# Ordering of the first layer-0 FFN weight prefetch on the SP queue against the sample GDN state

A Trainium2 kernel in raw Bass, reviewed for correctness before it was run.

## The reference

~~~python
import math
import jax, jax.numpy as jnp
from jax import lax
import numpy as np
D_MODEL = 1024
BATCH = 1
SEQ = 1024
DEPTH = 2
DEC_BATCH = 8
DEC_SEQ = 1
PAST_LEN = 2048
PAGE_SIZE = 128
N_EVEN = (DEPTH + 1) // 2
N_ODD = DEPTH // 2
HA = 4
DA = D_MODEL // (4 * HA)
DVA = 2 * DA
HB = 4
DKB = D_MODEL // (2 * HB)
DVB = D_MODEL // (2 * HB)
C_QKV_B = 2 * HB * DKB + HB * DVB
GDN_CONV = 4
GDN_CHUNK = 64
D_CONV = D_MODEL
CONV_W = 31
D_FF = -(-8 * D_MODEL // (3 * 256)) * 256
NUM_BUCKETS = 32
MAX_DISTANCE = 128
QBLOCK = 128
RMS_EPS = 1e-6
LN_EPS = 1e-5
IN_SIZES = (HA * 2 * DA, HA * 2 * DA, HA * DVA, C_QKV_B, HB * DVB, HB, HB)
IN_COLS = sum(IN_SIZES)
IN_SPLITS = tuple(int(s) for s in np.cumsum(IN_SIZES)[:-1])
MIX_OUT = HA * DVA + HB * DVB
kernel_name = 'hybrid_diffattn_gdn_conformer_step'
def rms_norm(x, w, eps=RMS_EPS):
    xf = x.astype(jnp.float32)
    y = xf * lax.rsqrt(jnp.mean(xf * xf, axis=-1, keepdims=True) + eps)
    return (y * w.astype(jnp.float32)).astype(x.dtype)
def layer_norm(x, g, b, eps=LN_EPS):
    xf = x.astype(jnp.float32)
    mu = jnp.mean(xf, axis=-1, keepdims=True)
    xc = xf - mu
    var = jnp.mean(xc * xc, axis=-1, keepdims=True)
    y = xc * lax.rsqrt(var + eps) * g.astype(jnp.float32) + b.astype(jnp.float32)
    return y.astype(x.dtype)
def l2_norm(x):
    xf = x.astype(jnp.float32)
    return xf * lax.rsqrt(jnp.sum(xf * xf, axis=-1, keepdims=True) + 1e-6)
def swiglu(x, wg, wu, wd):
    return (jax.nn.silu(x @ wg) * (x @ wu)) @ wd
def causal_dwconv(x_ext, w):
    return lax.conv_general_dilated(
        x_ext, w[:, None, :], window_strides=(1,), padding='VALID',
        dimension_numbers=('NWC', 'WIO', 'NWC'), feature_group_count=x_ext.shape[-1])
def t5_bucket(q_pos, k_pos):
    n = jnp.maximum(q_pos[:, None] - k_pos[None, :], 0)
    max_exact = NUM_BUCKETS // 2
    nf = jnp.maximum(n, 1).astype(jnp.float32)
    large = max_exact + (jnp.log(nf / max_exact) / math.log(MAX_DISTANCE / max_exact)
                         * (NUM_BUCKETS - max_exact)).astype(jnp.int32)
    large = jnp.minimum(large, NUM_BUCKETS - 1)
    return jnp.where(n < max_exact, n, large)
def diff_attn_core(q, k, v, q_pos, k_pos, lam, rel_bias):
    bias = jnp.transpose(rel_bias[t5_bucket(q_pos, k_pos)], (2, 0, 1)).astype(jnp.float32)
    s = jnp.einsum('bqhmd,bkhmd->bhmqk', q, k, preferred_element_type=jnp.float32) * DA ** -0.5
    s = s + bias[None, :, None]
    s = jnp.where(k_pos[None, :] <= q_pos[:, None], s, -jnp.inf)
    p = jax.nn.softmax(s, axis=-1)
    a = p[:, :, 0] - lam * p[:, :, 1]
    return jnp.einsum('bhqk,bkhe->bqhe', a.astype(v.dtype), v)
def diff_attn_prompt(q, k, v, lam, rel_bias):
    B, T = q.shape[:2]
    nb = T // QBLOCK
    qb = jnp.moveaxis(q.reshape(B, nb, QBLOCK, HA, 2, DA), 1, 0)
    k_pos = jnp.arange(T)
    def block(args):
        q_blk, i = args
        q_pos = i * QBLOCK + jnp.arange(QBLOCK)
        return diff_attn_core(q_blk, k, v, q_pos, k_pos, lam, rel_bias)
    o = lax.map(block, (qb, jnp.arange(nb)))
    return jnp.moveaxis(o, 0, 1).reshape(B, T, HA, DVA)
def diff_attn_sample(q, k_new, v_new, k_pool, v_pool, page_table, lam, rel_bias):
    db, s = q.shape[:2]
    past = page_table.shape[1] * k_pool.shape[1]
    k_past = k_pool[page_table].reshape(db, past, HA, 2, DA)
    v_past = v_pool[page_table].reshape(db, past, HA, DVA)
    k = jnp.concatenate([k_past, k_new.astype(k_past.dtype)], axis=1)
    v = jnp.concatenate([v_past, v_new.astype(v_past.dtype)], axis=1)
    q_pos = past + jnp.arange(s)
    k_pos = jnp.arange(past + s)
    return diff_attn_core(q, k, v, q_pos, k_pos, lam, rel_bias)
def gated_delta_chunked(q, k, v, beta, g, s0):
    f32 = jnp.float32
    B, T, H, DK = q.shape
    DV = v.shape[-1]
    C = min(GDN_CHUNK, T)
    pad = (-T) % C
    n = (T + pad) // C
    def prep(x):
        x = jnp.pad(x.astype(f32), [(0, 0), (0, pad)] + [(0, 0)] * (x.ndim - 2))
        x = x.reshape((B, n, C) + x.shape[2:])
        return jnp.moveaxis(jnp.moveaxis(x, 3, 2), 1, 0)
    q = prep(q) * DK ** -0.5
    k, v, beta, g = prep(k), prep(v), prep(beta), prep(g)
    g = jnp.cumsum(g, axis=-1)
    idx = jnp.arange(C)
    incl = idx[:, None] >= idx[None, :]
    strict = idx[:, None] > idx[None, :]
    diff = g[..., :, None] - g[..., None, :]
    decay = jnp.where(incl, jnp.exp(jnp.where(incl, diff, 0.0)), 0.0)
    k_beta = k * beta[..., None]
    v_beta = v * beta[..., None]
    L = jnp.where(strict, jnp.einsum('...id,...jd->...ij', k_beta, k) * decay, 0.0)
    eye = jnp.eye(C, dtype=f32)
    t_inv = lax.linalg.triangular_solve(eye + L, jnp.broadcast_to(eye, L.shape),
                                        left_side=True, lower=True, unit_diagonal=True)
    u = t_inv @ v_beta
    w = t_inv @ (k_beta * jnp.exp(g)[..., None])
    attn = jnp.einsum('...id,...jd->...ij', q, k) * decay
    g_last = g[..., -1]
    k_dec = k * jnp.exp(g_last[..., None] - g)[..., None]
    q_dec = q * jnp.exp(g)[..., None]
    def step(S, xs):
        u_c, w_c, attn_c, q_c, k_c, gl = xs
        v_new = u_c - w_c @ S
        o = q_c @ S + attn_c @ v_new
        S = S * jnp.exp(gl)[..., None, None] + jnp.einsum('bhck,bhcv->bhkv', k_c, v_new)
        return S, o
    S, o = lax.scan(step, s0.astype(f32), (u, w, attn, q_dec, k_dec, g_last))
    o = jnp.moveaxis(jnp.moveaxis(o, 0, 1), 2, 3).reshape(B, n * C, H, DV)[:, :T]
    return o, S
def gated_deltanet(qkv, beta_in, a_in, z, conv_state, s0, conv_w, a_log, dt_bias, norm_w):
    B, T = qkv.shape[:2]
    x_ext = jnp.concatenate([conv_state.astype(qkv.dtype), qkv], axis=1)
    conv_new = x_ext[:, -(GDN_CONV - 1):]
    h = jax.nn.silu(causal_dwconv(x_ext, conv_w))
    q, k, v = jnp.split(h, [HB * DKB, 2 * HB * DKB], axis=-1)
    q = l2_norm(q.reshape(B, T, HB, DKB))
    k = l2_norm(k.reshape(B, T, HB, DKB))
    v = v.reshape(B, T, HB, DVB)
    beta = jax.nn.sigmoid(beta_in.astype(jnp.float32))
    g = -jnp.exp(a_log.astype(jnp.float32)) * jax.nn.softplus(
        a_in.astype(jnp.float32) + dt_bias.astype(jnp.float32))
    o, s_new = gated_delta_chunked(q, k, v, beta, g, s0)
    o = rms_norm(o, norm_w) * jax.nn.silu(z.reshape(B, T, HB, DVB).astype(jnp.float32))
    return o.reshape(B, T, HB * DVB).astype(qkv.dtype), conv_new, s_new.astype(qkv.dtype)
def conformer_conv(xn, buf, w_pw1, b_pw1, w_dw, b_dw, ln_g, ln_b, w_pw2, b_pw2):
    a, gate = jnp.split(xn @ w_pw1 + b_pw1, 2, axis=-1)
    h = a * jax.nn.sigmoid(gate)
    x_ext = jnp.concatenate([buf.astype(h.dtype), h], axis=1)
    buf_new = x_ext[:, -(CONV_W - 1):]
    h = causal_dwconv(x_ext, w_dw) + b_dw
    h = jax.nn.silu(layer_norm(h, ln_g, ln_b))
    return h @ w_pw2 + b_pw2, buf_new
def setup_inputs(seed: int = 0) -> dict:
    key = jax.random.key(seed)
    keys = iter(jax.random.split(key, 48))
    f32 = jnp.float32
    def normal(shape, scale):
        return jax.random.normal(next(keys), shape, f32) * scale
    def gain(shape):
        return 1.0 + normal(shape, 0.05)
    n_pages = PAST_LEN // PAGE_SIZE
    n_used = DEC_BATCH * n_pages
    n_pool = n_used + max(1, n_used // 4)
    page_table = jax.random.permutation(next(keys), n_pool)[:n_used].reshape(
        DEC_BATCH, n_pages).astype(jnp.int32)
    dt = jnp.exp(jax.random.uniform(next(keys), (N_EVEN, HB), f32, math.log(1e-3), math.log(1e-1)))
    a_log = jnp.log(jax.random.uniform(next(keys), (N_EVEN, HB), f32, 1.0, 16.0))
    return {
        'x_prompt': normal((BATCH, SEQ, D_MODEL), 1.0),
        'x_sample': normal((DEC_BATCH, DEC_SEQ, D_MODEL), 1.0),
        'cache_attn_k': normal((N_EVEN, n_pool, PAGE_SIZE, HA, 2 * DA), 1.0),
        'cache_attn_v': normal((N_EVEN, n_pool, PAGE_SIZE, HA, DVA), 1.0),
        'page_table': page_table,
        'state_gdn_conv': normal((N_EVEN, DEC_BATCH, GDN_CONV - 1, C_QKV_B), 1.0),
        'state_gdn_s': normal((N_EVEN, DEC_BATCH, HB, DKB, DVB), 0.3),
        'state_conv_buf': normal((N_ODD, DEC_BATCH, CONV_W - 1, D_CONV), 0.5),
        'norm_mix': gain((DEPTH, D_MODEL)),
        'norm_ffn': gain((DEPTH, D_MODEL)),
        'norm_final': gain((D_MODEL,)),
        'w_in': normal((N_EVEN, D_MODEL, IN_COLS), D_MODEL ** -0.5),
        'w_out': normal((N_EVEN, MIX_OUT, D_MODEL), MIX_OUT ** -0.5),
        'gdn_conv_w': normal((N_EVEN, GDN_CONV, C_QKV_B), GDN_CONV ** -0.5),
        'gdn_A_log': a_log,
        'gdn_dt_bias': dt + jnp.log(-jnp.expm1(-dt)),
        'gdn_norm_w': gain((N_EVEN, DVB)),
        'lam_q1': normal((N_EVEN, DA), 0.1),
        'lam_k1': normal((N_EVEN, DA), 0.1),
        'lam_q2': normal((N_EVEN, DA), 0.1),
        'lam_k2': normal((N_EVEN, DA), 0.1),
        'diff_subln_w': gain((N_EVEN, DVA)),
        'rel_bias': normal((NUM_BUCKETS, HA), 0.5),
        'conv_w_pw1': normal((N_ODD, D_MODEL, 2 * D_CONV), D_MODEL ** -0.5),
        'conv_b_pw1': normal((N_ODD, 2 * D_CONV), 0.02),
        'conv_w_dw': normal((N_ODD, CONV_W, D_CONV), CONV_W ** -0.5),
        'conv_b_dw': normal((N_ODD, D_CONV), 0.02),
        'conv_ln_g': gain((N_ODD, D_CONV)),
        'conv_ln_b': normal((N_ODD, D_CONV), 0.02),
        'conv_w_pw2': normal((N_ODD, D_CONV, D_MODEL), D_CONV ** -0.5),
        'conv_b_pw2': normal((N_ODD, D_MODEL), 0.02),
        'ffn_w_gate': normal((DEPTH, D_MODEL, D_FF), D_MODEL ** -0.5),
        'ffn_w_up': normal((DEPTH, D_MODEL, D_FF), D_MODEL ** -0.5),
        'ffn_w_down': normal((DEPTH, D_FF, D_MODEL), D_FF ** -0.5),
    }
def reference(x_prompt, x_sample, cache_attn_k, cache_attn_v, page_table,
              state_gdn_conv, state_gdn_s, state_conv_buf,
              norm_mix, norm_ffn, norm_final, w_in, w_out,
              gdn_conv_w, gdn_A_log, gdn_dt_bias, gdn_norm_w,
              lam_q1, lam_k1, lam_q2, lam_k2, diff_subln_w, rel_bias,
              conv_w_pw1, conv_b_pw1, conv_w_dw, conv_b_dw, conv_ln_g, conv_ln_b,
              conv_w_pw2, conv_b_pw2, ffn_w_gate, ffn_w_up, ffn_w_down):
    f32 = jnp.float32
    xp, xs = x_prompt, x_sample
    k_p, v_p, k_s, v_s = [], [], [], []
    gc_p, gc_s, gs_p, gs_s = [], [], [], []
    cb_p, cb_s = [], []
    for layer in range(DEPTH):
        if layer % 2 == 0:
            e = layer // 2
            lam_init = 0.8 - 0.6 * math.exp(-0.3 * layer)
            lam = (jnp.exp(jnp.sum(lam_q1[e].astype(f32) * lam_k1[e].astype(f32)))
                   - jnp.exp(jnp.sum(lam_q2[e].astype(f32) * lam_k2[e].astype(f32))) + lam_init)
            def mix_even(x, attend, conv_state, s0):
                B, T, _ = x.shape
                h = rms_norm(x, norm_mix[layer]) @ w_in[e]
                qa, ka, va, qkv_b, z_b, beta_b, a_b = jnp.split(h, IN_SPLITS, axis=-1)
                ka = ka.reshape(B, T, HA, 2, DA)
                va = va.reshape(B, T, HA, DVA)
                oa = attend(qa.reshape(B, T, HA, 2, DA), ka, va)
                oa = (rms_norm(oa, diff_subln_w[e], LN_EPS) * (1.0 - lam_init)).reshape(B, T, HA * DVA)
                ob, conv_new, s_new = gated_deltanet(qkv_b, beta_b, a_b, z_b, conv_state, s0,
                                                     gdn_conv_w[e], gdn_A_log[e], gdn_dt_bias[e],
                                                     gdn_norm_w[e])
                y = jnp.concatenate([oa.astype(x.dtype), ob], axis=-1) @ w_out[e]
                return x + y, ka.reshape(B, T, HA, 2 * DA), va, conv_new, s_new
            bp = xp.shape[0]
            xp, kr, vr, cn, sn = mix_even(
                xp, lambda q, k, v: diff_attn_prompt(q, k, v, lam, rel_bias),
                jnp.zeros((bp, GDN_CONV - 1, C_QKV_B), xp.dtype),
                jnp.zeros((bp, HB, DKB, DVB), f32))
            k_p.append(kr); v_p.append(vr); gc_p.append(cn); gs_p.append(sn)
            xs, kr, vr, cn, sn = mix_even(
                xs, lambda q, k, v: diff_attn_sample(q, k, v, cache_attn_k[e], cache_attn_v[e],
                                                     page_table, lam, rel_bias),
                state_gdn_conv[e], state_gdn_s[e])
            k_s.append(kr); v_s.append(vr); gc_s.append(cn); gs_s.append(sn)
        else:
            c = layer // 2
            def mix_odd(x, buf):
                y, buf_new = conformer_conv(rms_norm(x, norm_mix[layer]), buf,
                                            conv_w_pw1[c], conv_b_pw1[c], conv_w_dw[c], conv_b_dw[c],
                                            conv_ln_g[c], conv_ln_b[c], conv_w_pw2[c], conv_b_pw2[c])
                return x + y, buf_new
            xp, bn = mix_odd(xp, jnp.zeros((xp.shape[0], CONV_W - 1, D_CONV), xp.dtype))
            cb_p.append(bn)
            xs, bn = mix_odd(xs, state_conv_buf[c])
            cb_s.append(bn)
        xp = xp + swiglu(rms_norm(xp, norm_ffn[layer]), ffn_w_gate[layer], ffn_w_up[layer], ffn_w_down[layer])
        xs = xs + swiglu(rms_norm(xs, norm_ffn[layer]), ffn_w_gate[layer], ffn_w_up[layer], ffn_w_down[layer])
    y_prompt = rms_norm(xp, norm_final)
    y_sample = rms_norm(xs, norm_final)
    new_k_prompt = jnp.stack(k_p)
    new_v_prompt = jnp.stack(v_p)
    new_k_sample = jnp.stack(k_s)
    new_v_sample = jnp.stack(v_s)
    new_gdn_conv_prompt = jnp.stack(gc_p)
    new_gdn_conv_sample = jnp.stack(gc_s)
    new_gdn_s_prompt = jnp.stack(gs_p)
    new_gdn_s_sample = jnp.stack(gs_s)
    new_conv_buf_prompt = jnp.stack(cb_p)
    new_conv_buf_sample = jnp.stack(cb_s)
    return (y_prompt, y_sample, new_k_prompt, new_v_prompt, new_k_sample, new_v_sample,
            new_gdn_conv_prompt, new_gdn_conv_sample, new_gdn_s_prompt, new_gdn_s_sample,
            new_conv_buf_prompt, new_conv_buf_sample)
_drawn_inputs = setup_inputs
def setup_inputs(seed=0):
    import zlib
    import numpy as np
    out = dict(_drawn_inputs(seed))
    spreads = {}
    factors = {'lam_k1': 3.903,
     'lam_q2': 4.351,
     'lam_k2': 6.445,
     'conv_b_pw1': 2.677,
     'conv_b_dw': 3.207,
     'conv_ln_b': 6.053,
     'conv_b_pw2': 3.86}
    for name, (base, spread) in spreads.items():
        noise = np.random.default_rng([zlib.crc32(name.encode()), seed]).standard_normal(out[name].shape)
        drawn = base * np.exp(spread * noise) if base else spread * noise
        out[name] = __import__('jax').numpy.asarray(drawn.astype(out[name].dtype))
    for name, factor in factors.items():
        out[name] = (out[name] * factor).astype(out[name].dtype)
    return out
~~~

## The kernel before

This version failed with a data race:

~~~text
RaceCondition: Single-core race (core 0)
WRITE(big) without proper synchronization with prior op READ(big) which is PE instruction #2407, but this WRITE is only synchronized with PE instructions through #2388. The current op is SDMA packets on HWDGE queue of SP (qSPDynamicHW) engines 0,1,2,3,4,5,6,7,8,9,10,11,12,13,14,15 (#340 on engine 0).
Prior Instruction I-4505 :  PE Matmult wait:S[sst_add]>=8 out=[dt.float32@bank_set+2048:[[4096, 128], [1, 1]]] in=[dt.float32@small_set+388:[[512, 128], [1, 1]], dt.float32@big_set+17544:[[22704, 128], [1, 128]]] start_tensor_calc=True stop_tensor_calc=True tile_size=(128, 128) tile_position=(0, 0) 
Current Instruction I-1261 :  SP DMACopy wait:S[sst_in]>=32 out=[dt.float32@big_set+16752:[[22704, 128], [128, 8], [1, 128]]] in=[dt.float32@in_ffn_w_gate_set:[[2816, 128], [360448, 8], [1, 128]]] queue=qSPDynamicHW mode=Copy oob_is_err=True cce_op=AluOpType.bypass single_packet=False ant_dge_precooked=True  update:S[raw_in0]+=16
Prior Instruction Traceback:
  File
~~~

Parts that the change does not touch are left out, as marked.

~~~python
import math
from contextlib import ExitStack
import numpy as np
import concourse.bass as bass
from concourse import mybir
F32, I32, U8, F32R = mybir.dt.float32, mybir.dt.int32, mybir.dt.uint8, mybir.dt.float32r
ALU = mybir.AluOpType
ACT = mybir.ActivationFunctionType
AX = mybir.AxisListType
ds = bass.ds
P = 128
D = 1024
KD = D // P
T = 1024
NB = T // P
B = 8
TT = T + B
NCH = 3
CH = TT // NCH
H = 4
DA = 64
FF = 2816
KF = FF // P
SLAB = KF // 2
CW = 31
GW = 4
CQ = 1536
PAST = 2048
PG = 16
NBUCKET, MAXD = 32, 128
NEG = -1e30
LN_EPS = 1e-5
LAM0 = 0.8 - 0.6 * math.exp(-0.3 * 0)
LEVELS = 7
GL = T + CW - 1 + B
V_MIX0, V_MIX1, V_FFN0, V_FFN1, V_FIN, V_BA, V_BG, V_BDW, V_LG, V_LB, V_BPW2, V_WDW = range(12)
NV = V_WDW + CW
# ... lines 38 to 113 left out
def build(nc, a, o):
    with ExitStack() as ctx:
        def sb(name, shape, dt=F32):
            return ctx.enter_context(nc.sbuf_tensor(name, shape, dt))
        def sem(name):
            return ctx.enter_context(nc.semaphore(name))
        bank = ctx.enter_context(nc.psum_tensor("bank", [P, 8, 512], F32))
# ... lines 121 to 153 left out
        park = nc.dram_tensor("park", (P, KD * TT), F32, kind="Internal")
        brow = nc.dram_tensor("brow", (P, H, 384), F32, kind="Internal")
        decay_rows_out = nc.dram_tensor("decay_rows", (NB * H, P), F32, kind="Internal")
# ... lines 157 to 198 left out
        LN_EXP = "natural_log_exp_and_others"
# ... lines 200 to 310 left out
        CONSTS = 16 * (9 + 19)
        def setup_pe(pe):
# ... lines 313 to 328 left out
            R = B * (GW - 1)
# ... lines 330 to 484 left out
        GRP = [1, 2, 3, 4, 6, 8, 10, 12]
# ... lines 486 to 497 left out
        def att_pe(pe):
# ... lines 499 to 503 left out
            def scores(h, i):
                for m in range(2):
# ... lines 506 to 510 left out
                    L = (i + 1) * P
# ... lines 512 to 670 left out
        RAW = T + GW - 1 + B
# ... lines 672 to 688 left out
        QB_JOB = (1, 2, 6, 10, 14, 17, 21, 25)
        GATES_JOB, GCOL_JOB, ROWS_JOB, L2_JOB = 3, 9, 18, 9
        TURN_JOB, BMAX_JOB, SUM_JOB = 34, 35, 38
        X = B * 2 * H
# ... lines 693 to 703 left out
        NG = NB + B
# ... lines 705 to 708 left out
        CC = NB * H
# ... lines 710 to 1089 left out
        NL = LEVELS - 1
        LVH = NL // 2
# ... lines 1092 to 1106 left out
        PAGES = (13, 12, 12, 12, 11, 12, 11, 12, 7)
        G0 = B * PG - sum(PAGES)
        SAMPLE_AT = {1: 1, 2: 2, 4: 3, 5: 4, 6: 5, 8: 6}
        KK, VT, QK, KT = 1, 2, 3, 4
# ... lines 1111 to 1156 left out
        U = B * H
# ... lines 1158 to 1163 left out
        s_act = Marks(sem("sample_act"), s_egs=1, gn_copied=3, sa_log=1, sa_rstd=1, row_copied=1)
        sst_in, sst_mm, sst_add, so_full, s_done = (sem(x) for x in ("sst_in", "sst_mm", "sst_add", "so_full", "s_done"))
        x_back = sem("x_back")
        misc_out = sem("misc_out")
        STORES = 7
# ... lines 1169 to 1183 left out
        LN = L2 + 1
# ... lines 1185 to 1212 left out
        ON_BANK = (1, 0, 1, 0, 4, 6, 4, 6, 5, 4, 5, 4)
        g_out = Gemm(g_sems, 2, (8, 9, 10, 11))
        NJ = NCH * KD
# ... lines 1216 to 1728 left out
        def out_pe(pe):
# ... lines 1730 to 1772 left out
            def queries_samples():
                pe.wait_ge(sst_add, 8)
                for u in range(U):
                    mm = pe.matmul(bank[:, 4, u:u + 1], sst[:, u, :], s_q[:, u:u + 1], start=True, stop=True)
                mm.then_inc(so_full, 1)
            pe.wait_ge(vn_copied, NB)
            page_column(pe, B - 1, 5)
# ... lines 1780 to 1813 left out
            job_out(11)
            queries_samples()
            job_out(12)
            job_out(13)
            on_sum(pe, 8, 5)
            on_sum(pe, 9, 4)
            job_out(14)
            on_sum(pe, 10, 5)
            on_sum(pe, 11, 4)
            for J in range(15, 19):
                job_out(J)
            norm_mm(pe, f0.nn, 1)
            for J in range(19, NJ):
                job_out(J)
            w_rounds[1] += 2
        def out_act(act, f, cut):
            def ready(c, m):
                for par in range(2):
                    out_read(act, KD * c + 2 * m + par)
            def gn_copy(n):
                s_pe.wait(act, "gn_full", n + 1)
                act.activation(grow3[:, n, :], bank[0:GW - 1 + B, (4, 6, 7)[n], :], ACT.Copy).then_inc(s_act.sem, 1)
            s_dve.wait(act, "s_cols", 1)
            act.activation(s_eg, small[:, 320 + 32:384], ACT.Exp).then_inc(s_act.sem, 1)
            for q in range(H, 2 * H):
                on_square(act, q)
            for n in range(3):
                gn_copy(n)
            s_pe.wait(act, "sa_mm", 1)
            act.activation(s_arstd, bank[:, 5, 0:U], ACT.Ln, scale=1.0 / P, bias=1e-5).then_inc(s_act.sem, 1)
            s_act.wait(act, "sa_log", 1)
            act.activation(s_arstd, s_arstd, ACT.Exp, scale=-0.5).then_inc(s_act.sem, 1)
            for q in range(H, 2 * H - 1):
                on_root(act, q, ON_BANK[q])
            s_pe.wait(act, "row_full", 1)
            act.activation(srow, bank[0:U, 5, 0:2 * P], ACT.Copy).then_inc(s_act.sem, 1)
            on_root(act, 2 * H - 1, ON_BANK[2 * H - 1])
            norm_squares(act, f.nn, 0, x, ready)
            norm_root(act, f.nn, 0)
            stream_high(act, f, 0)
            for q in range(2 * H, 3 * H):
                on_square(act, q)
            for q in range(2 * H, 3 * H):
                on_root(act, q, ON_BANK[q])
            norm_squares(act, f.nn, 1, x, ready)
            norm_root(act, f.nn, 1)
            stream_high(act, f, 1)
            act.wait_ge(misc_out, 16 * 5)
            cut(0)
            cut(1)
            norm_squares(act, f.nn, 2, x, ready)
            norm_root(act, f.nn, 2)
            stream_high(act, f, 2)
        def out_dve(dve, step):
            def add(J):
                c, n = J // KD, J % KD
                g_out.wait_full(dve, J // 12, J % 12)
                dve.wait_ge(x_back, 16 * (c + 1))
                d = x[:, n, chunk(c)]
                dve.tensor_tensor(d, d, bank[:, J % 4, 0:CH], ALU.add).then_inc(g_out.free[J % 2], 1)
            def row_square():
                step(dve.tensor_tensor(s_att.rearrange("p (b h) -> p b h", b=B), ownw.rearrange("p (b h) -> p b h", b=B),
                                       sq[:, 2 * H:3 * H, :].rearrange("p h b -> p b h"), ALU.mult))
                dve.wait_ge(sacc_done, B)
                step(dve.tensor_tensor(s_att, s_att, sacc, ALU.add))
                dve.tensor_tensor(s_asq, s_att, s_att, ALU.mult).then_inc(s_dve.sem, 1)
            def row_mixed():
                s_act.wait(dve, "sa_rstd", 1)
                dve.scalar_tensor_tensor(mix[:, 0:H, T:TT].rearrange("p h b -> p b h"), s_att.rearrange("p (b h) -> p b h", b=B), hw[:, 0:1],
                                         s_arstd.rearrange("p (b h) -> p b h", b=B), ALU.mult, ALU.mult).then_inc(s_dve.sem, 1)
            def values_samples():
                s_pe.wait(dve, "ks_full", 1)
                s_act.wait(dve, "s_egs", 1)
                step(dve.tensor_tensor(s_vn, bank[:, 7, 0:U], s_eg, ALU.mult))
                step(dve.tensor_tensor(s_vn, s_v, s_vn, ALU.subtract))
                dve.tensor_tensor(s_vn, s_vn, s_beta, ALU.mult).then_inc(s_dve.sem, 1)
            def decay_state():
                step(dve.tensor_tensor(sst, sst, s_eg.unsqueeze(2).to_broadcast([P, U, P]), ALU.mult))
            def spread(j):
                if j == 0:
                    s_act.wait(dve, "row_copied", 1)
                if j >= 2:
                    dve.wait_ge(sst_mm, j - 1)
                dve.tensor_tensor(vbig[:, j % 2], ident[0:U, 4 * j:4 * j + 4].unsqueeze(2).to_broadcast([U, 4, P]),
                                  srow[:, 0:P].unsqueeze(1).to_broadcast([U, 4, P]), ALU.mult).then_inc(s_dve.sem, 1)
            def state_in(j):
                dve.wait_ge(sst_mm, j + 1)
                d = sst[:, 4 * j:4 * j + 4, :]
                dve.tensor_tensor(d, d, bank[:, 4 + j % 2, :].rearrange("p (u e) -> p u e", u=4), ALU.add).then_inc(sst_add, 1)
            page_column_in(dve, B - 1, 5)
            row_square()
            sample_columns(dve)
            add(0)
            add(1)
            add(2)
            row_mixed()
            on_scale(dve, 4)
            on_gate(dve, 4)
            add(3)
            values_samples()
            decay_state()
            on_scale(dve, 5)
            on_gate(dve, 5)
            add(4)
            on_scale(dve, 6)
            on_gate(dve, 6)
            spread(0)
            spread(1)
            add(5)
            on_scale(dve, 7)
            on_gate(dve, 7)
            add(6)
            state_in(0)
            spread(2)
            state_in(1)
            spread(3)
            add(7)
            state_in(2)
            spread(4)
            state_in(3)
            spread(5)
            norm_add(dve, f0.nn, 0)
            add(8)
            state_in(4)
            spread(6)
            state_in(5)
            spread(7)
            add(9)
            state_in(6)
            state_in(7)
            add(10)
            dve.wait_ge(misc_out, 16 * 5)
            norm_apply(dve, f0.nn, 0, x, x_scaled, V_FFN0)
            add(11)
            dve.wait_ge(so_full, 1)
            dve.tensor_copy(mix[:, H:2 * H, T:TT].rearrange("p h b -> p b h"), bank[:, 4, 0:U].rearrange("p (b h) -> p b h", b=B)).then_inc(s_done, 1)
            stream_low(dve, f0, 0)
            add(12)
            add(13)
            for q in (8, 9):
                on_scale(dve, q)
            for q in (8, 9):
                on_gate(dve, q)
            add(14)
            for q in (10, 11):
                on_scale(dve, q)
            for q in (10, 11):
                on_gate(dve, q)
            add(15)
            norm_add(dve, f0.nn, 1)
            add(16)
            add(17)
            add(18)
            norm_apply(dve, f0.nn, 1, x, x_scaled, V_FFN0)
            add(19)
            stream_low(dve, f0, 1)
            for J in range(20, NJ):
                add(J)
            norm_add(dve, f0.nn, 2)
            norm_apply(dve, f0.nn, 2, x, x_scaled, V_FFN0)
            stream_low(dve, f0, 2)
        class Ffn:
            UP, ROUND = 12, 12 + KD * NCH
            def __init__(self, layer, nn):
                self.layer, self.nn = layer, nn
                self.gemm = self.down = Gemm(g_sems, KF // 2, (self.ROUND - 1,) * 4)
                self.units0 = layer * 6 * (KF // 2)
                self.hid0 = layer * 6 * (KF // 2)
        HID = KD * TT
        SPL = HID + 4 * TT
        C1 = KD * (GL + TT)
        xh = rounded("xh", "res_a", 0, [P, KD, TT])
        xl = rounded("xl", "big", 0, [P, KD, TT])
        x_scaled = flat(0, KD, TT)
        hh = rounded("hh", "big", HID, [P, 2, TT])
        hl = rounded("hl", "big", HID + 2 * TT, [P, 2, TT])
        WQ = 3
        wflat = wring[:].rearrange("p s k n -> p (s k n)")
        raw_w = [wflat[:, r * D:(r + 1) * D] for r in range(WQ)]
        raw_first = [flat(C1, D), probs[:].rearrange("p b g x -> p (b g x)")]
        wh = [rounded(f"wh{u}", "big", SPL + (4 - u) * 2 * D, [P, D]) for u in range(5)] + [rounded("wh5", "wring", WQ * D, [P, D])]
        wl = [rounded(f"wl{u}", "big", SPL + (4 - u) * 2 * D + D, [P, D]) for u in range(5)] + [rounded("wl5", "wring", (WQ + 1) * D, [P, D])]
        raw_in = [sem(f"raw_in{r}") for r in range(WQ)]
        wh_done, w_cut = sem("wh_done"), sem("w_cut")
        xh_done, x_cut = sem("xh_done"), sem("x_cut")
        hid_cut = sem("hid_cut")
        f0 = Ffn(0, 1)
        def ffn_sp(sp, f, before):
            wg, wu, wd = (a[n][f.layer] for n in ("ffn_w_gate", "ffn_w_up", "ffn_w_down"))
            def load(i, u, dst):
                if u < 4:
                    src = cols((wg, wu)[u % 2], i * 2 + u // 2)
                    sp.dma_start(dst.rearrange("p (k n) -> p k n", k=KD), src).then_inc(raw_in[u % WQ], 16)
                else:
                    sp.dma_start(dst, wd[ds(i * (2 * P) + (u - 4) * P, P), :]).then_inc(raw_in[u % WQ], 16)
            if f.layer:
                before.wait_full(sp, 0, 0)
                sp.wait_ge(misc_out, 16 * STORES)
            else:
                sp.wait_ge(sst_in, 32)
            load(0, 0, raw_first[0])
            load(0, 1, raw_first[1])
            before.wait_full(sp, 1, 10 if f.layer else 6)
            load(0, 2, raw_w[2])
            load(0, 3, raw_w[0])
            load(0, 4, raw_w[1])
            sp.wait_ge(w_cut, f.units0 + 3)
            load(0, 5, raw_w[2])
            with sp.Fori(1, KF // 2) as i:
                for u in range(6):
                    sp.wait_ge(w_cut, i * 6 + (f.units0 + u - WQ + 1))
                    load(i, u, raw_w[u % WQ])
        def cut_products(pe, bank_out, terms, done):
            for n, (h, l, mh, ml) in enumerate(terms):
                pe.matmul(bank_out, h, mh, start=(n == 0), stop=False)
                pe.matmul(bank_out, h, ml, start=False, stop=False)
                mm = pe.matmul(bank_out, l, mh, start=False, stop=(n == len(terms) - 1))
            mm.then_inc(done, 1)
        def ffn_pe(pe, f, nxt):
            g = f.gemm
            def up(i, t, c, u, first=False):
                if first and t == u == 0:
                    pe.wait_ge(x_cut, NCH * f.layer + c + 1)
                if c == 0:
                    pe.wait_ge(w_cut, i * 6 + (f.units0 + 2 * t + u + 1))
                j, s = 6 * t + 2 * c + u, 2 * t + u
                g.wait_bank(pe, i, j)
                if first and f.layer == 0 and j < 4:
                    out_read(pe, NJ - 4 + j)
                cut_products(pe, bank[:, j % 6, 0:CH], [(wh[s][:, k * P:(k + 1) * P], wl[s][:, k * P:(k + 1) * P],
                             xh[:, k, chunk(c)], xl[:, k, chunk(c)]) for k in range(KD)], g.full)
            def down(i, c, n):
                if n == 0:
                    pe.wait_ge(hid_cut, i * 6 + (f.hid0 + 3 + NCH + c + 1))
                j = f.UP + KD * c + n
                g.wait_bank(pe, i, j)
                cut_products(pe, bank[:, j % 6, 0:CH], [(wh[4 + k][:, n * P:(n + 1) * P], wl[4 + k][:, n * P:(n + 1) * P],
                             hh[:, k, chunk(c)], hl[:, k, chunk(c)]) for k in range(2)], g.full)
            def body(i, first=False, last=False):
                for t in range(2):
                    for c in range(NCH):
                        for u in range(2):
                            up(i, t, c, u, first)
                            if first and t == c == u == 0:
                                norm_mm(pe, f.nn, 2)
                pe.wait_ge(w_cut, i * 6 + (f.units0 + 6))
                for c in range(NCH):
                    for n in range(KD):
                        down(i, c, n)
                        if last and c and n == 5:
                            norm_mm(pe, nxt, c - 1)
            body(0, first=True)
            with pe.Fori(1, g.rounds - 1) as i:
                body(i)
            body(g.rounds - 1, last=True)
        def ffn_act(act, f, before, nxt):
            def cut(i, u, raw=None):
                act.wait_ge(raw_in[u % WQ], i * 32 + 16 * (f.units0 // WQ + u // WQ + 1))
                act.activation(wh[u][:, :], raw_w[u % WQ] if raw is None else raw, ACT.Copy).then_inc(wh_done, 1)
            def gates(i, t):
                for c in range(NCH):
                    g.wait_full(act, i, 6 * t + 2 * c)
                    act.wait_ge(hid_cut, i * 6 + (f.hid0 + NCH * t + c + 1))
                    act.activation(tmp[:, c, :], bank[:, 2 * c, 0:CH], ACT.Silu).then_inc(g.free[0], 1)
            g = f.gemm
            if f.layer:
                bridge_act(act, before, f, lambda u: cut(0, u, raw_first[u]))
            else:
                out_act(act, f, lambda u: cut(0, u, raw_first[u]))
            act.wait_ge(w_cut, f.units0 + 1)
            cut(0, 2)
            cut(0, 3)
            def body(i, last):
                g.wait_full(act, i, -1)
                cut(i, 4)
                cut(i, 5)
                g.wait_read(act, i, -2)
                gates(i, 0)
                if not last:
                    g.wait_full(act, i, 5)
                    cut(i + 1, 0)
                    cut(i + 1, 1)
                gates(i, 1)
                if not last:
                    g.wait_full(act, i, 11)
                    cut(i + 1, 2)
                    cut(i + 1, 3)
            with act.Fori(0, g.rounds - 1) as i:
                body(i, False)
            body(g.rounds - 1, True)
            def ready(c, m):
                for par in range(2):
                    g.wait_pair(act, g.rounds - 1, f.UP + KD * c + 2 * m + par, par)
            act.wait_ge(hid_cut, 6 * g.rounds + f.hid0 + 3)
            act.preload_act_table_set(LN_EXP)
            for c in range(NCH):
                norm_squares(act, nxt, c, x, ready)
                norm_root(act, nxt, c)
        def stream_high(act, f, c):
            act.wait_ge(n_out, KD * (NCH * f.nn + c + 1))
            act.activation(xh[:, :, chunk(c)], x_scaled[:, :, chunk(c)], ACT.Copy).then_inc(xh_done, 1)
        def stream_low(dve, f, c):
            dve.wait_ge(xh_done, NCH * f.layer + c + 1)
            dve.tensor_tensor(xl[:, :, chunk(c)], x_scaled[:, :, chunk(c)], xh[:, :, chunk(c)].bitcast(F32), ALU.subtract).then_inc(x_cut, 1)
        def ffn_pool(pool, f):
            def cut(i, u, raw):
                pool.wait_ge(wh_done, i * 6 + (f.units0 + u + 1))
                pool.tensor_tensor(wl[u][:, :], raw, wh[u][:, :].bitcast(F32), ALU.subtract).then_inc(w_cut, 1)
            for u in range(6):
                cut(0, u, raw_first[u] if u < 2 else raw_w[u % WQ])
            with pool.Fori(1, KF // 2) as i:
                for u in range(6):
                    cut(i, u, raw_w[u % WQ])
        def ffn_dve(dve, f, nxt, out, wv, step):
            g = f.gemm
            if f.layer == 0:
                dve.sem_inc(hid_cut, 3)
            def hidden(i):
                for t in range(2):
                    for c in range(NCH):
                        g.wait_full(dve, i, 6 * t + 2 * c + 1)
                        g.wait_pair(dve, i, 6 * t + 2 * c, 0)
                        dve.tensor_tensor(tmp[:, c, :], bank[:, 2 * c + 1, 0:CH], tmp[:, c, :], ALU.mult).then_inc(g.free[1], 1)
                        g.wait_pair(dve, i, 6 * t + 2 * c, 1)
                        step(dve.tensor_copy(hh[:, t, chunk(c)], tmp[:, c, :]))
                        dve.tensor_tensor(hl[:, t, chunk(c)], tmp[:, c, :], hh[:, t, chunk(c)].bitcast(F32), ALU.subtract).then_inc(hid_cut, 1)
            def add(i, c, n):
                j = f.UP + KD * c + n
                g.wait_full(dve, i, j)
                dve.tensor_tensor(x[:, n, chunk(c)], x[:, n, chunk(c)], bank[:, j % 6, 0:CH], ALU.add).then_inc(g.free[j % 2], 1)
            with dve.Fori(0, g.rounds - 1) as i:
                step.enter(i, 6)
                hidden(i)
                for c in range(NCH):
                    for n in range(KD):
                        add(i, c, n)
            step.leave(g.rounds - 1)
            i = g.rounds - 1
            hidden(i)
            for n in range(KD):
                add(i, 0, n)
            for n in range(KD):
                add(i, 1, n)
                if n == 2:
                    norm_add(dve, nxt, 0)
            norm_add(dve, nxt, 1)
            for n in range(KD):
                add(i, 2, n)
                if n == 2:
                    norm_apply(dve, nxt, 0, x, out, wv)
            norm_apply(dve, nxt, 1, x, out, wv)
            norm_add(dve, nxt, 2)
            norm_apply(dve, nxt, 2, x, out, wv)
        g_pw1 = Gemm(g_sems, 4, (4, 5, 10, 11))
        g_pw2 = Gemm(g_sems, 2, (8, 9, 10, 11))
        f1 = Ffn(1, 4)
        w_pw1 = a["conv_w_pw1"].rearrange("e k n -> (e k) n")
        w_pw2 = a["conv_w_pw2"].rearrange("e k n -> (e k) n")
        HIST = CW - 1
        glu = flat(0, KD, GL)
        cout = flat(KD * GL, KD, TT)
        C1 = KD * (GL + TT)
        shist = flat(C1, KD, B, HIST)
        srows2 = flat(C1 + 2 * T, 2, D, parts=B * HIST // 2)
        ssum8 = small[:, 0:KD * B].rearrange("p (k b) -> p k b", k=KD)
        wprod = flat(C1, 2, T)
        wacc = flat(C1 + 2 * T, 2, T)
        crow = flat(C1, D, parts=HIST + B)
        NPE, NPOOL = 1, 11
        NPE_LAST, NPOOL_LAST = 10, 8
        diag_room = [probs[:].rearrange("p b g x -> p (b g x)")[:, q * P:(q + 1) * P] for q in range(8)]
        diag_room += [aw[:].rearrange("p b g h -> p (b g h)")[:, q * P:(q + 1) * P] for q in range(4)]
        diag_room += [flat(C1 + 4 * T + q * P, P) for q in range(14)]
        diags = [[diag_room[n * NPE + q] for q in range(NPE)] for n in range(KD - 1)]
        diags += [[diag_room[(KD - 1) * NPE + q] for q in range(NPE_LAST)]]
        diag_set, taps_full = sem("diag_set"), sem("taps_full")
        hist_zero, hist_in, hist_full, hist_copied, hist_used = (sem(x) for x in ("hist_zero", "hist_in", "hist_full", "hist_copied", "hist_used"))
        tap_in, tap_added, tile_conv = sem("tap_in"), sem("tap_added"), sem("tile_conv")
        crow_full, crow_copied, samples_conv = sem("crow_full"), sem("crow_copied"), sem("samples_conv")
        mu_full, mu_in, centred, ln_silu = sem("mu_full"), sem("mu_in"), sem("centred"), sem("ln_silu")
        def pe_taps(n):
            return NPE if n < KD - 1 else NPE_LAST
        def pool_taps(n):
            return NPOOL if n < KD - 1 else NPOOL_LAST
        def acc(n):
            return bank[:, 4 + 2 * (n % 2):6 + 2 * (n % 2), :]
        def pw1_bank(t, c, u):
            return 2 * ((NCH * t + c) % 2) + u
        def pw1_wait_bank(pe, i, j):
            pe.wait_ge(g_pw1.free[j % 2], i * (g_pw1.per // 2) + (g_pw1.jobs0 // 2 + j // 2 + 2))
        def glu_ready(eng, n):
            g_pw1.wait_pair(eng, n // 2, 6 * (n % 2) + 4, 1)
        def pw1_sp(sp):
            source = lambda i, s: cols(w_pw1, i * 2 + (s // 2 + KD * (1 - s % 2)))
            sp.wait_ge(w_cut, f0.units0 + 6 * f0.down.rounds)
            for s in range(4):
                if s == 2:
                    f0.down.wait_full(sp, f0.down.rounds - 1, f0.ROUND - 1)
                sp.dma_start(wring[:, s, 0:KD, :], source(0, s)).then_inc(w_in[s], 16)
            with sp.Fori(1, g_pw1.rounds) as i:
                for s in range(4):
# ... lines 2215 to 2367 left out
        SPLIT = [(0, 4), (4, 8), (8, NPOOL)]
# ... lines 2369 to 2448 left out
        Y_ACT = 5
# ... lines 2450 to 2549 left out
INS = ["x_prompt", "x_sample", "cache_attn_k", "cache_attn_v", "page_table", "state_gdn_conv", "state_gdn_s",
# ... lines 2551 to 2554 left out
OUTS = [("y_prompt", (1, T, D)), ("y_sample", (B, 1, D)), ("new_k_prompt", (1, 1, T, H, P)), ("new_v_prompt", (1, 1, T, H, P)),
# ... lines 2556 to 2558 left out
def kernel(**inputs):
# ... lines 2560 to 2563 left out
    for name, v in {**{n: inputs[n] for n in INS}, **shape_constants()}.items():
        v = np.ascontiguousarray(v)
        arrays[f"in_{name}"] = v
        a[name] = nc.dram_tensor(f"in_{name}", v.shape, mybir.dt.from_np(v.dtype), kind="ExternalInput").ap()
    o = {name: nc.dram_tensor(f"out_{name}", shape, F32, kind="ExternalOutput").ap() for name, shape in OUTS}
# ... lines 2569 to 2572 left out
~~~

## The change

The layer-0 FFN starts fetching its first two weight slabs while the output projection is still running, into a staging area in `big` and into the idle `probs` tile. That staging area shares bytes with the sample recurrent state `sst`, which is stored to DRAM and also read by the PE to form the sample outputs. The SP queue now waits for the PE's completion count on that read as well as for the store, so the prefetch begins only when both consumers have finished.

~~~diff
--- before.py
+++ after.py
@@ -2010,8 +2010,9 @@
                 before.wait_full(sp, 0, 0)
                 sp.wait_ge(misc_out, 16 * STORES)
             else:
                 sp.wait_ge(sst_in, 32)
+                sp.wait_ge(so_full, 1)
             load(0, 0, raw_first[0])
             load(0, 1, raw_first[1])
             before.wait_full(sp, 1, 10 if f.layer else 6)
             load(0, 2, raw_w[2])
~~~

## The check

The check is the build for the chip, then a run in the instruction-level simulator with its race detector on. The run must end, and the outputs must be finite and agree with the reference within bounds. The ways it can end:

A. it passes
B. a data race: two accesses to the same memory (SBUF, PSUM or DRAM) that nothing orders, a PSUM bank conflict among them
C. a semaphore race: a wait that different increments can meet, or an increment or clear that is not ordered with a wait and can change what the wait sees
D. deadlock or hang: instructions wait on each other for ever, whether the build finds the cycle, the simulator stops, or the run times out
E. NaN or inf turns up in an output or on the way
F. wrong values: finite, but they differ from the reference by more than the check allows
G. a read of memory that was never written or still holds another tile's data, or an access out of bounds
H. the build refuses the kernel: no space, an operand or instruction that the hardware rules do not allow, or a check of the builder such as low-precision accumulation
I. the chip stops the program with an error

## The review, before the run

**Overlap to be ordered.** `C1 = KD * (GL + TT)` = 8·(1062+1032) = 16752, so `raw_first[0]` covers columns 16752 to 17776 of `big`. The report puts the first `sst` block at 17544, which is 17·TT. Blocks u = 0 and u = 1 (17544 to 17800) therefore share bytes with the slab.

Users of `sst` near the end:
- **DVE** writes it in `state_in(7)`, which raises `sst_add` to 8.
- **The state store** appears to be what brings `sst_in` to 32.
- **PE** reads it in `queries_samples`.

The old wait covered the first two only. `mm.then_inc(so_full, 1)` sits on the last of the U = 32 matmuls. The Trainium skill's TensorE page says matmuls complete in program order, so `so_full >= 1` covers u = 0 and u = 1 too. The reported pair is closed.

**Deadlock.** `so_full` needs `job_out(11)` and `sst_add >= 8`.
- Job 11 uses bank 3, freed by `add(7)`. `state_in(7)` comes before `add(10)`.
- Neither depends on a slab that `ffn_sp` loads.
- The first ACT consumer of `raw_in` is `cut(0)`, after `stream_high(act, f, 1)`. That needs `norm_mm(pe, f0.nn, 1)`, which PE issues after job 18.
- SP's next wait, `before.wait_full(sp, 1, 6)`, is job 18, which is after `queries_samples` in PE order.

No cycle is visible. `so_full` is raised once in the code shown, and DVE already waits for 1.

**Later writers over `sst`.** SPL = 12·1032 = 12384.
- `wh0` is 20576 to 21600, `wl0` ends at 22624, and `wh1`/`wl1` cover 18528 to 20576. `sst` spans 17544 to 21640.
- ACT's `cut(0)` and `cut(1)` wait on `raw_in`, whose DMAs now follow `so_full`. Pool follows ACT through `wh_done`. The new wait orders these writes against the PE read as well.
- `wh2` (16480 to 17504) and `wl2` (17504 to 18528) overlay `raw_first[0]`. ACT has `act.wait_ge(w_cut, f.units0 + 1)` before `cut(0, 2)`, so Pool has finished with slab 0. Pool's wait on `wh_done` for unit 2 covers `wl2`, since ACT raises that count only after its `w_cut` wait.

**The other staging tile.** `raw_first[1]` is `probs`. The last `page_column(pe, B - 1, 5)` precedes `queries_samples`. DVE passes `sacc_done >= B` before any `state_in`. Sample attention should be finished with `probs` by then.

**Columns 16752 to 17544.** This is TT-slot 16, and its earlier owner is in omitted code. `on_gate` for q = 8 to 11 still runs after the prefetch starts, so a z tile in slot 16 would race. The size 22·TT suggests twelve qkv tiles, four z tiles, one gate tile, four slots for `sst` and one more. That would leave slot 16 free by now, but it is an inference.

**Ring and counts.** `load(0,2..4)` fill `raw_w[2]`, `raw_w[0]` and `raw_w[1]` after job 18. `load(0,5)` waits for `w_cut >= 3`, so unit 2 is cut. In the loop, `load(1,0)` waits for 4, so unit 3 is cut. The sources in ACT and Pool match (`raw_first` for u < 2).

**Least trusted place.** `load(0,0)` and `load(0,3)` both raise `raw_in[0]`, and `cut(0)` waits for 16. `load(0,3)` waits for job 18 and not for that cut, so both could in principle be in flight. The Trainium skill's DMA page warns that two such DMAs sharing a semaphore can satisfy a partial count together. Here they share one queue, and about six GEMM jobs separate their issue. Slab 0 should land first in the run, but a strict semaphore check could object. `raw_in[1]` has the same pattern with loads 1 and 4.

**Other.** Shapes, dtypes, arithmetic and PSUM use do not change. Layer 1 takes the other branch and is untouched.

A 0.67, B 0.16, C 0.07, D 0.03, E 0.01, F 0.03, G 0.01, H 0.01, I 0.01

Forecast: A

## The result

The version failed with a semaphore race.

~~~text
SemaphoreRace: Activation (I-10123) waits for semaphore $227 raw_in0 >= 16, which can be met by SP (I-1262) (incremented it to 16) and also by SP (I-1266) (incremented it to 32): on hardware the wait may pass after either.
~~~

## The repair

A later version passed the same check. Against the failing version:

~~~diff
--- before.py
+++ after.py
@@ -2010,19 +2010,21 @@
                 before.wait_full(sp, 0, 0)
                 sp.wait_ge(misc_out, 16 * STORES)
             else:
                 sp.wait_ge(sst_in, 32)
                 sp.wait_ge(so_full, 1)
             load(0, 0, raw_first[0])
             load(0, 1, raw_first[1])
             before.wait_full(sp, 1, 10 if f.layer else 6)
             load(0, 2, raw_w[2])
+            sp.wait_ge(w_cut, f.units0 + 1)
             load(0, 3, raw_w[0])
+            sp.wait_ge(w_cut, f.units0 + 2)
             load(0, 4, raw_w[1])
             sp.wait_ge(w_cut, f.units0 + 3)
             load(0, 5, raw_w[2])
             with sp.Fori(1, KF // 2) as i:
                 for u in range(6):
                     sp.wait_ge(w_cut, i * 6 + (f.units0 + u - WQ + 1))
                     load(i, u, raw_w[u % WQ])
         def cut_products(pe, bank_out, terms, done):
             for n, (h, l, mh, ml) in enumerate(terms):
~~~

## Why

**The fault.** `raw_in[0]` carries two prefetches at once. `load` does `.then_inc(raw_in[u % WQ], 16)` with `WQ = 3`, so `load(0, 0, raw_first[0])` and `load(0, 3, raw_w[0])` both raise it. Nothing places the second behind the wait meant for the first.

**The numbers.** ACT's `cut` waits for `i * 32 + 16 * (f.units0 // WQ + u // WQ + 1)`. For layer 0, `units0` is 0, so unit 0 waits for 16 and unit 3 for 32. Only unit 0 of layer 0 waits for 16 on `raw_in[0]`, so the reported Activation wait is `cut(0)` in `out_act`. The first two increments of `raw_in[0]`, in SP order, are loads 0 and 3. They are the report's "incremented it to 16" and "incremented it to 32".

**The order of events.**
- SP issues loads 0 and 1, then stops at `before.wait_full(sp, 1, ...6)`. That is job 12 + 6 = 18. It then issues loads 2, 3 and 4 with no further wait.
- ACT reaches `cut(0)` only after `stream_high(act, f, 1)`, which waits on `n_out`.
- The matching `norm_apply(dve, f0.nn, 1, ...)`, whose body is left out but which appears to raise `n_out`, follows `add(18)` in DVE order, and `add(18)` waits for job 18 to be full.

So the completion of job 18 releases load 3 on SP, and it must also come before ACT's wait. The wait can still be pending or not yet reached when load 3 increments. Either increment can satisfy `>= 16`, as the tool says.

`raw_in[1]` has the same shape with loads 1 and 4. `raw_in[2]` does not: `sp.wait_ge(w_cut, f.units0 + 3)` stands before `load(0, 5, raw_w[2])`.

**The change under review.** `sp.wait_ge(so_full, 1)` has nothing to do with this message. It orders the prefetch behind the PE read of `sst`, and the passing version keeps it. The unguarded loads 3 and 4 were already in the earlier version, whose run reported the data race at the first slab load. Whether that version would have gone on to the semaphore report was not run.

**The repair.** `sp.wait_ge(w_cut, f.units0 + 1)` before load 3 removes the reported fault. The chain is:
1. ACT's wait on `raw_in[0]` passes.
2. ACT's copy raises `wh_done`.
3. Pool waits `wh_done >= 1`, subtracts, and raises `w_cut` to 1.
4. SP issues load 3.

The increment to 32 now happens after the wait for 16 has passed. This is a cure, because load 3 can no longer supply any part of unit 0's count.

`sp.wait_ge(w_cut, f.units0 + 2)` does the same for loads 1 and 4. The first added wait would not cover them, since `w_cut >= 1` says nothing about ACT's wait for unit 1. The message names only `raw_in0`; no run of a version with just the first added wait is shown.

The repair adds no cycle: units 0 and 1 are cut from `raw_first` and need neither load 3 nor load 4. The later version passed. Loop trips already held the rule: `load(1, 0)` waits for `w_cut >= 4`, after unit 3 is cut.

**Not settled.** The added waits also run for layer 1. Whether layer 1's first loads would have been reported depends on omitted code and was not run.

## On a chip

Harm is possible but would need a large skew between DMA engines. The Trainium skill's DMA page says that two DMAs in flight on one semaphore can meet a count before the first has fully landed: 15 engines' increments from load 0 plus one from load 3 make 16, and ACT would then copy part of `raw_first[0]` stale. Loads 0 and 3 are issued far apart on one queue, so load 0 has probably landed and the early pass would then be harmless; no chip run is shown.

## The review in hindsight

The review found the exact place and the mechanism: "`load(0,3)` waits for job 18 and not for that cut, so both could in principle be in flight." It also named the twin on `raw_in[1]`. It still gave C only 0.07 and forecast A.

The step that went wrong is "Slab 0 should land first in the run, but a strict semaphore check could object." That weighed likely timing. The semaphore check asks for an order, not a likely timing: here no line places the second increment behind the wait or behind the first increment.

The review already held the deciding facts. Its deadlock paragraph places `cut(0)` after `norm_mm(pe, f0.nn, 1)`, "which PE issues after job 18", and job 18 is also what releases load 3. Together they show that load 3 may be issued before ACT's wait is even reached, so load 3 running ahead of that wait was a likely schedule, not a remote one.

The contrast was also in its ring paragraph. `load(0,5)` has a `w_cut` wait protecting the reuse of `raw_in[2]`, and loads 3 and 4 have none. Asking of each `raw_in[r]` what the second load waits for would have settled it before any run. The 0.16 on B seems to rest on an older owner of slot 16, and the passing version did nothing about that.

## What to carry to other kernels

For each semaphore that several DMAs share, where a consumer waits for less than their total, take the second DMA and name the wait that places it behind the consumer's wait for the first, or behind the first DMA's completion; separate destination buffers do not help when the count is shared. Check the prologue of a ring as strictly as its loop, since the first loads are often issued without the loop's guard. Expected landing order is not an ordering. When a fix clears a first report, also check the same stream for faults that the earlier run had not yet reached.
